# A change to a kernel

A Trainium2 kernel in raw Bass. Each change is traced through the code before it is run; then its result is given, and at the end why.

## The inputs

From the reference program:

~~~python
D_MODEL = 1024
BATCH = 1
SEQ = 2048
DEPTH = 1
DEC_BATCH = 1
DEC_SEQ = 64
PAST_LEN = 512
CHUNK = 64
EPS = 1e-6
GLA_HEADS = 4
GLA_DK = 64
GLA_DV = 128
GLA_KW = GLA_HEADS * GLA_DK
GLA_VW = GLA_HEADS * GLA_DV
GLA_RANK = 16
GLA_TAU = 16.0
POOL_WINDOWS = (2, 4, 8, 16)
POOL_GROUPS = 4
POOL_GW = 128
POOL_W = POOL_GROUPS * POOL_GW
POOL_BUF = 15
GDN_HEADS = 4
GDN_DK = 128
GDN_DV = 128
GDN_KW = GDN_HEADS * GDN_DK
GDN_VW = GDN_HEADS * GDN_DV
CONV_W = 4
GDN_CONV_CH = 2 * GDN_KW + GDN_VW
N_BRANCH = 3
SPLIT_SIZES = (GLA_KW, GLA_KW, GLA_VW, GLA_RANK, GLA_VW,
               POOL_W, POOL_W,
               GDN_CONV_CH, GDN_HEADS, GDN_HEADS, GDN_VW,
               N_BRANCH * D_MODEL)
D_IN = sum(SPLIT_SIZES)
kernel_name = 'hybrid_gla_pool_gdn_stream_step'
_drawn_inputs = setup_inputs
def setup_inputs(seed: int = 0) -> dict:
    key = jax.random.key(seed)
    ks = jax.random.split(key, 24)
    f32 = jnp.float32
    def nrm(k, shape, scale):
        return jax.random.normal(k, shape, f32) * scale
    dt = jnp.exp(jax.random.uniform(ks[21], (DEPTH, GDN_HEADS), f32, math.log(1e-3), math.log(1e-1)))
    return {
        'x_prompt': nrm(ks[0], (BATCH, SEQ, D_MODEL), 1.0),
        'x_sample': nrm(ks[1], (DEC_BATCH, DEC_SEQ, D_MODEL), 1.0),
        'state_gla': nrm(ks[2], (DEPTH, DEC_BATCH, GLA_HEADS, GLA_DK, GLA_DV), 0.3),
        'state_gdn': nrm(ks[3], (DEPTH, DEC_BATCH, GDN_HEADS, GDN_DK, GDN_DV), 0.1),
        'cache_gdn_conv': nrm(ks[4], (DEPTH, DEC_BATCH, CONV_W - 1, GDN_CONV_CH), 1.0),
        'cache_pool': nrm(ks[5], (DEPTH, DEC_BATCH, POOL_BUF, POOL_W), 1.0),
        'norm_pre': 1.0 + nrm(ks[6], (DEPTH, D_MODEL), 0.05),
        'w_in': nrm(ks[7], (DEPTH, D_MODEL, D_IN), D_MODEL ** -0.5),
        'gla_wf2': nrm(ks[8], (DEPTH, GLA_RANK, GLA_KW), GLA_RANK ** -0.5),
        'gla_bf': nrm(ks[9], (DEPTH, GLA_KW), 0.1),
        'gla_norm': 1.0 + nrm(ks[10], (DEPTH, GLA_VW), 0.05),
        'gla_wo': nrm(ks[11], (DEPTH, GLA_VW, D_MODEL), GLA_VW ** -0.5),
        'pool_w': nrm(ks[12], (DEPTH, POOL_GROUPS, POOL_GW, POOL_GW), POOL_GW ** -0.5),
        'pool_scale': 1.0 + nrm(ks[13], (DEPTH, POOL_W), 0.1),
        'pool_wo': nrm(ks[14], (DEPTH, POOL_W, D_MODEL), POOL_W ** -0.5),
        'gdn_conv': nrm(ks[15], (DEPTH, CONV_W, GDN_CONV_CH), CONV_W ** -0.5),
        'gdn_a_log': jnp.log(jax.random.uniform(ks[16], (DEPTH, GDN_HEADS), f32, 1.0, 16.0)),
        'gdn_dt_bias': dt + jnp.log(-jnp.expm1(-dt)),
        'gdn_norm': 1.0 + nrm(ks[17], (DEPTH, GDN_VW), 0.05),
        'gdn_wo': nrm(ks[18], (DEPTH, GDN_VW, D_MODEL), GDN_VW ** -0.5),
        'w_out': nrm(ks[19], (DEPTH, D_MODEL, D_MODEL), D_MODEL ** -0.5),
        'norm_post': 1.0 + nrm(ks[20], (DEPTH, D_MODEL), 0.05),
    }
def setup_inputs(seed=0):
    import zlib
    import numpy as np
    out = dict(_drawn_inputs(seed))
    spreads = {}
    factors = {}
    for name, (base, spread) in spreads.items():
        noise = np.random.default_rng([zlib.crc32(name.encode()), seed]).standard_normal(out[name].shape)
        drawn = base * np.exp(spread * noise) if base else spread * noise
        out[name] = jnp.asarray(drawn.astype(out[name].dtype))
    for name, factor in factors.items():
        out[name] = (out[name] * factor).astype(out[name].dtype)
    return out
~~~

## The kernel

This version passes the check below. Parts that the changes do not touch are left out, as marked.

~~~python
from contextlib import ExitStack
import concourse.bass as bass
from concourse import mybir
F32 = mybir.dt.float32
F32R = mybir.dt.float32r
ALU = mybir.AluOpType
ACT = mybir.ActivationFunctionType
P = 128
DM = 1024
KD = DM // P
NP_ = 2048
NS_ = 64
NT = NP_ + NS_
TILES = 6
TW = NT // TILES
HEADS = 4
CHUNKS = NP_ // P
# ... lines 18 to 21 left out
ROW = NT + 2 * 15
# ... lines 23 to 41 left out
HALF_TOKENS = NT // 2
# ... lines 43 to 82 left out
class ChunkInputs:
# ... lines 84 to 91 left out
    def at(self, a, b):
        return self.bytes[:, a:b]
    def load(self, sp, d, c, p, n=P):
        feat = d["feat"]
        sp.dma_start(self.inputs[:, p, :, 0:n], feat[:, R_GLA_K:R_END, bass.ds(c * P, n)]).then_inc(self.landed[p], 16)
        for half in range(2):
            rows = slice(HALF * half, HALF * half + HALF)
            sp.dma_start(self.q_pad[rows, p, half::2, 0:n],
                         feat[rows, R_GLA_Q:R_GLA_Q + 2, bass.ds(c * P, n)]).then_inc(self.landed[p], 16)
# ... lines 101 to 124 left out
MIDDLE = PROJ_TILES // 2
PROJ_W = 416
MIDDLE_PART = HALF_TOKENS - MIDDLE * PROJ_W
# ... lines 128 to 133 left out
class Halves:
# ... lines 135 to 140 left out
    def tile(self, k, t):
        if t == MIDDLE:
            at = self.starts[0] + k * HALF_TOKENS + MIDDLE * PROJ_W
            step = self.starts[1] - self.starts[0] - MIDDLE * PROJ_W
            return bass.AP(self.words[:, :].tensor, at, [[self.row, P], [step, 2], [1, MIDDLE_PART]])
        half, start = (0, t * PROJ_W) if t < MIDDLE else (1, MIDDLE_PART + (t - MIDDLE - 1) * PROJ_W)
# ... lines 147 to 168 left out
def project_phase(nc, d, hi, lo, consts, weights, first):
    with ExitStack() as ctx, Held(nc) as held:
        def sb(name, shape, dt=F32):
            return ctx.enter_context(nc.sbuf_tensor(name, shape, dt))
        def sem(name):
            return held.add(nc.alloc_semaphore(name))
        w_hi, w_lo = weights.hi, weights.lo
        rows = [0, 2 * ROW, 3 * ROW, 3 * ROW + 2 * SIG_W, 3 * ROW + 2 * SIG_W + 4 * P]
        X = first.at(rows[0], rows[1]).rearrange("p (s t) -> p s t", s=2)
        T = first.at(rows[1], rows[2])
# ... lines 179 to 182 left out
        IN = 4
        x_in = [X[:, 1, 0:DM], X[:, 1, DM:2 * DM], T[:, 0:DM], T[:, DM:2 * DM]]
        x_scaled = [Y[:, 0, 0:DM], Y[:, 0, DM:2 * DM]]
        gain = first.at(rows[2], rows[2] + DM)
# ... lines 187 to 203 left out
        gain_landed = sem("gain_landed")
        x_landed = [sem(f"x_landed{b}") for b in range(IN)]
# ... lines 206 to 249 left out
        with nc.Block() as block:
# ... lines 251 to 383 left out
            def _(act):
# ... lines 385 to 388 left out
                def statistics(t):
                    u, n = t % 2, norm_width(t)
                    act.wait_ge(x_landed[t % IN], (t // IN + 1) * 16)
# ... lines 392 to 394 left out
                    nc.scalar.activation(logs[:, u:u + 1], sums[:, u:u + 1], ACT.Ln, bias=eps[:, 0:1],
                                         scale=1.0 / DM).then_inc(logs_ready, 1)
# ... lines 397 to 495 left out
                def conv_sigmoid(j, p):
                    act.wait_ge(conv_ready, j + 1)
                    nc.scalar.activation(T[:, 0:NT], Y[:, p, 0:NT], ACT.Sigmoid).then_inc(conv_sig_ready, 1)
                def squares(j, p):
                    act.wait_ge(conv_silu_ready, j + 1)
                    nc.scalar.activation(T[:, 0:NT], Y[:, p, 0:NT], ACT.Square).then_inc(squares_ready, 1)
# ... lines 502 to 562 left out
            def _(dve):
                nc.vector.memset(eps[:, :], EPS).then_inc(eps_set, 1)
                def scale(t):
# ... lines 566 to 569 left out
                    nc.vector.scalar_tensor_tensor(x_scaled[t % 2][0:n], x_in[t % IN][0:n],
                                                   rstd[0:n, t % 2:t % 2 + 1], gain[0:n, :],
                                                   ALU.mult, ALU.mult).then_inc(scaled_ready, 1)
# ... lines 573 to 578 left out
                dve.wait_ge(gain_landed, 16)
# ... lines 580 to 595 left out
                nc.vector.scalar_tensor_tensor(T[g_rows, 0:NT], X[g_rows, 0, 0:NT], -1.0, X[g_rows, 0, 0:NT],
                                               ALU.mult, ALU.max).then_inc(dve_done, 1)
# ... lines 598 to 604 left out
                for c in range(CHUNKS + 1):
                    at = slice(c * P, c * P + (P if c < CHUNKS else NS_))
# ... lines 607 to 609 left out
                for b in range(2):
# ... lines 611 to 619 left out
                    nc.vector.scalar_tensor_tensor(X[:, 1, 0:NT], T[:, 0:NT], -1.0, T[:, 0:NT],
                                                   ALU.mult, ALU.max).then_inc(dve_done, 1)
# ... lines 622 to 624 left out
                def silu_block(f, m, p):
                    for t in range(PROJ_TILES):
                        dve.wait_ge(sig_ready, m * PROJ_TILES + (t + 1))
                        b = f - F_SILU
                        nc.vector.scalar_tensor_tensor(Y[:, p, span(t)], dense[:, (t + p) % 2, 0:width(t)],
                                                       column(small, b + S_ZNORM),
                                                       sig[:, (t + 1 - p) % 2, 0:width(t)],
                                                       ALU.mult, ALU.mult).then_inc(dve_free, 1)
# ... lines 633 to 648 left out
                def windows(g):
# ... lines 650 to 665 left out
                    step(nc.vector.scalar_tensor_tensor(
                        src[:, POOL_HALO:POOL_HALO + win - 1], src[:, POOL_HALO:POOL_HALO + win - 1],
                        float(win), consts[:, C_CNT:C_CNT + win - 1], ALU.mult, ALU.mult))
                    D = X[:, 1]
                    nc.vector.scalar_tensor_tensor(D[:, 0:NP_], src[:, POOL_HALO:POOL_HALO + NP_], 1.0 / win,
                                                   U[:, POOL_HALO:POOL_HALO + NP_], ALU.mult, ALU.subtract)
                    nc.vector.scalar_tensor_tensor(
                        D[:, NP_:NT], src[:, 2 * POOL_HALO + NP_:2 * POOL_HALO + NT], 1.0 / win,
                        U[:, 2 * POOL_HALO + NP_:2 * POOL_HALO + NT], ALU.mult,
                        ALU.subtract).then_inc(pool_d_ready, 1)
                def mapped(g):
                    if g >= 1:
                        dve.wait_ge(pool_stored, 16 * g)
                    for t in range(PROJ_TILES):
                        n = (2 + g) * PROJ_TILES + t
                        dve.wait_ge(side_ready, n + 1)
                        nc.vector.scalar_tensor_tensor(
                            Y[:, 1, span(t)], side[:, n % 2, 0:width(t)],
                            small[:, S_PSCALE + g:S_PSCALE + g + 1], Y[:, 0, span(t)],
                            ALU.mult, ALU.mult).then_inc(side_free, 1)
                for g in range(4):
# ... lines 687 to 690 left out
                    for t in range(PROJ_TILES):
                        next(steps_left, None)
                        dve.wait_ge(sig_ready, (8 + g) * PROJ_TILES + t + 1)
                        nc.vector.tensor_tensor(Y[:, 0, span(t)], dense[:, t % 2, 0:width(t)],
                                                sig[:, (t + g) % 2, 0:width(t)], ALU.mult).then_inc(dve_free, 1)
# ... lines 696 to 700 left out
                def conv(j, p, stored=None):
# ... lines 702 to 705 left out
                    tap(1, nc.vector.tensor_copy(X[:, p, CONV_HALO + NP_:2 * CONV_HALO + NP_],
                                                 conv_cache[:, bass.ds(j, 1), :].rearrange("p a b -> p (a b)")))
                    for s, end in ((0, CONV_HALO + NP_), (1, 2 * CONV_HALO + NT)):
                        nc.vector.tensor_copy(conv_out[:, s, bass.ds(j, 1), :].rearrange("p a b -> p (a b)"),
                                              X[:, p, end - CONV_HALO:end])
                    if stored is not None:
                        dve.wait_ge(qkv_stored[p], stored)
                    def w(i):
                        return small[:, bass.ds(j * 4 + (S_CONV + i), 1)]
                    runs = ((0, NP_, 0), (NP_, NT, CONV_HALO))
                    for i in range(4):
                        for a, b, off in runs:
                            src = X[:, p, a + off + i:b + off + i]
                            if i == 0:
                                ins = nc.vector.tensor_scalar(Y[:, p, a:b], src, w(0), None, ALU.mult)
                            else:
                                ins = nc.vector.scalar_tensor_tensor(Y[:, p, a:b], src, w(i), Y[:, p, a:b],
                                                                     ALU.mult, ALU.add)
# ... lines 724 to 727 left out
                def conv_silu(j, p, last=False):
                    dve.wait_ge(conv_sig_ready, j + 1)
                    ins = nc.vector.tensor_tensor(Y[:, p, 0:NT], Y[:, p, 0:NT], T[:, 0:NT], ALU.mult)
                    ins.then_inc(qkv_ready if last else conv_silu_ready, 1)
                def conv_norm(j, p):
                    dve.wait_ge(norm_ready, j + 1)
                    nc.vector.tensor_tensor(Y[:, p, 0:NT], Y[:, p, 0:NT], T[:, 0:NT],
                                            ALU.mult).then_inc(qkv_ready, 1)
# ... lines 736 to 759 left out
                nc.vector.memset(first.q_pad[HALF:P, :, 0::2, :], 0.0).then_inc(first.pad_set, 1)
            @block.sync
            def _(sp):
                def load_x(t):
# ... lines 764 to 771 stand in the diff
                    weights.load(sp, d, f, f)
                for t in range(IN, norm_tiles):
                    sp.wait_ge(scaled_ready, t - IN + 1)
                    load_x(t)
                sp.wait_ge(scaled_ready, norm_tiles)
# ... lines 777 to 794 left out
                def store(dst, row, ready, count, stored):
                    sp.wait_ge(ready, count)
                    sp.dma_start(dst, row).then_inc(stored, 16)
                load_next(0, 0)
                def copied(i, p):
                    load_next(i * 2 + (F_COPY + 1 - p), p)
                    sp.wait_ge(act_free, i * (2 * PROJ_TILES) + (A_COPY + 2 - p) * PROJ_TILES)
                    sp.dma_start(feat[:, bass.ds(i * 2 + (1 - p), 1)].rearrange("p a n -> p (a n)"),
# ... lines 803 to 806 left out
                store(feat[:, R_LOGF], T[:, 0:NT], logf_ready, 1, special_stored)
# ... lines 808 to 810 left out
                store(feat[:, R_LOGF + 1], T[:, 0:NT], logf_ready, 2, special_stored)
                store(feat[:, R_GB], X[:, 0, 0:NT], logf_ready, 2, special_stored)
# ... lines 813 to 816 left out
                with sp.Fori(0, 4) as i:
                    for p in (1, 0):
                        load_next(i * 2 + (F_SILU + 1 - p), p)
                        sp.wait_ge(dve_free, i * (2 * PROJ_TILES) + (2 - p) * PROJ_TILES)
                        sp.dma_start(feat[:, bass.ds(i * 2 + (R_GLA_Z + 1 - p), 1)]
                                     .rearrange("p a n -> p (a n)"), Y[:, p, 0:NT]) \
                            .then_inc(silu_stored[p], 16)
                for g in range(4):
                    load_next(F_POOL + 2 * g, 1)
                    if g >= 1:
                        store(outs[:, 3 + g], Y[:, 1, 0:NT], side_free, (2 + g) * PROJ_TILES, pool_stored)
                    load_next(F_POOL + 2 * g + 1, 0)
                store(outs[:, 7], Y[:, 1, 0:NT], side_free, 6 * PROJ_TILES, pool_stored)
                load_next(F_CONV, 1)
                load_next(F_CONV + 1, 0)
                with sp.Fori(0, 5) as i:
                    for p in (1, 0):
                        load_next(i * 2 + (F_CONV + 3 - p), p)
                        sp.wait_ge(qkv_ready, i * 2 + (2 - p))
                        sp.dma_start(feat[:, bass.ds(i * 2 + (R_GDN_Q + 1 - p), 1)]
# ... lines 837 to 839 left out
                store(feat[:, R_GDN_V + 2], Y[:, 1, 0:NT], qkv_ready, 11, qkv_stored[1])
                load_next(F_GATE + 1, 0)
                store(feat[:, R_GDN_V + 3], Y[:, 0, 0:NT], qkv_ready, 12, qkv_stored[0])
# ... lines 843 to 846 left out
                with sp.Fori(0, EARLY_GATES // 2 - 2) as i:
                    for p in (1, 0):
                        load_next(i * 2 + (F_GATE + 3 - p), p)
                        sp.wait_ge(act_free, i * (2 * PROJ_TILES) + (A_GATE + 2 - p) * PROJ_TILES)
                        sp.dma_start(gates[:, bass.ds(i * 2 + (1 - p), 1)].rearrange("p a n -> p (a n)"),
# ... lines 852 to 856 left out
                for n in range(EARLY_GATES - 4, EARLY_GATES - 1):
                    p = 1 - n % 2
                    store(gates[:, n], Y[:, p, 0:NT], act_free, (A_GATE + n + 1) * PROJ_TILES, gate_stored[p])
# ... lines 860 to 862 left out
                for a, b in ((0, 1), (2, 3), (4, 4)):
                    at = slice(span(a).start, span(b).stop)
                    store(gates[:, n, at], Y[:, 0, at], act_free, (A_GATE + n) * PROJ_TILES + b + 1, gate_stored[0])
# ... lines 866 to 869 left out
def chunk_phase(nc, d, consts, h_hi, h_lo, late, early_split, weights, first):
    TURNS = LEVELS - 2
    LEVEL_GROUPS = (range(0, 4), range(4, LEVELS))
    with ExitStack() as ctx, Held(nc) as held:
# ... lines 874 to 891 left out
        X = sb("X", [P, HEADS, HALF])
# ... lines 893 to 946 left out
        h_landed = [held.add(nc.alloc_semaphore(f"h_landed{t}")) for t in range(3)]
        h_good = [held.add(nc.alloc_semaphore(f"h_good{t}")) for t in range(3)]
# ... lines 949 to 952 left out
        gate_taken = held.add(nc.alloc_semaphore("gate_taken"))
# ... lines 954 to 966 left out
        def preload(eng, names):
            for name in names:
                if name in EARLY:
                    eng.sem_inc(S[name], 1)
        def half_of(h):
            return slice(64 * (h % 2), 64 * (h % 2) + 64)
        def levels_of(n):
            return n.bit_length() - 1
        with nc.Block() as block:
            @block.sync
            def _(sp):
                def load_rows(c, p, n=P):
                    g = feat[AT_G:AT_G + HEADS, R_GB, bass.ds(c * P, n)]
                    sp.dma_start(g_row[:, p, :, 0:n], g.rearrange("(a h) t -> a h t", a=1)
                                 .to_broadcast([P, HEADS, n])).then_inc(row_landed[p], 16)
# ... lines 982 to 984 left out
                def load_h(t):
                    cols = slice(t * TW, (t + 1) * TW)
                    for part, h in enumerate((h_hi, h_lo)):
                        sp.dma_start(h[:, :, cols].bitcast(F32), d["h_second"][:, part, :, cols]) \
# ... lines 989 to 994 stand in the diff
                        load_gate_w(c + 1, 0, next_half)
                    for T in range(TILES):
                        r, t = T // 3, T % 3
# ... lines 998 to 1003 stand in the diff
                                     .rearrange("p a n -> p (a n)"), gate_row[:, T % 2]) \
                            .then_inc(gate_stored[T % 2], 16)
                        if T == 0 and next_half is not None:
                            sp.wait_ge(gate_w_split, c * 2 + (F_LATE + 2))
                            load_gate_w(c + 1, 1, next_half)
                def store(c, n=P):
                    now(sp, "outg_ready", c)
# ... lines 1011 to 1016 stand in the diff
                    sp.sem_inc(gate_stored[q], 16)
# ... lines 1018 to 1025 stand in the diff
                with sp.Fori(0, CHUNKS // 4 - 1) as i:
                    for p in range(2):
                        gate_traffic(i * 2 + p, 0, 0)
                        outputs(i * 2 + p, p)
# ... lines 1030 to 1040 stand in the diff
                        outputs(i * 2 + p, p)
                gate_traffic(CHUNKS - 2, 1, 1)
                store(CHUNKS - 2)
                load(CHUNKS, 0, NS_)
                gate_traffic(CHUNKS - 1, 1, None)
                store(CHUNKS - 1)
# ... lines 1047 to 1058 left out
                for q in range(2):
                    sp.wait_ge(gate_stored[q], 16 * (LATE_GATES * TILES // 2 + 1))
                late.load_in_chunk_phase(sp, d)
                store(CHUNKS, NS_)
# ... lines 1063 to 1068 left out
            def per_chunk(eng, chunk, first_round=0):
# ... lines 1070 to 1073 left out
                sample = (CHUNKS, i + 1, 0, NS_)
# ... lines 1075 to 1079 left out
            def _(pe):
# ... lines 1081 to 1085 left out
                def parts(this, then):
# ... lines 1087 to 1091 left out
                    def gate_products(count):
                        count *= 3
                        for g in range(steps[0], 0 if sample else steps[0] + count):
                            T, k, part = g // (3 * KD), g // 3 % KD, g % 3
                            r, t = T // 3, T % 3
                            if g % (9 * KD) == 0:
                                pe.wait_ge(gate_w_split, c * 2 + (F_LATE + r + 1))
                            if k == 0 and part == 0:
                                pe.wait_ge(gate_taken, c * TILES + (T + 1))
                                pe.wait_ge(h_good[t], c + 1)
                            w = gate_w_lo if part == 2 else gate_w_hi
                            h = h_lo if part == 1 else h_hi
                            mm = matmul(gate_bank[:, T % 2, 0:TW], w[:, slot(r), k], h[:, k, t * TW:(t + 1) * TW],
# ... lines 1105 to 1277 left out
                one, two, sample = (CHUNKS - 2, i, 0, P), (CHUNKS - 1, i, 1, P), (CHUNKS, i + 1, 0, NS_)
# ... lines 1279 to 1284 left out
            def _(act):
# ... lines 1286 to 1297 left out
                def gates_out(c, t):
                    if isinstance(c, int) and c == CHUNKS:
                        return
                    act.wait_ge(gate_ready, c * TILES + (t + 1))
                    act.wait_ge(gate_stored[t % 2], c * (TILES // 2 * 16) + (t // 2 + 1) * 16)
                    copy(gate_row[:, t % 2], gate_bank[:, t % 2, 0:TW]).then_inc(gate_taken, 1)
# ... lines 1304 to 1325 left out
                def chunk(this, then):
# ... lines 1327 to 1358 left out
                    now(act, "U", c)
                    copy(U[0:n], ring[2][0:n]).then_inc(S["U_taken"], 1)
                    before(act, "outg_ready", c)
                    head_norm(c, n, 1, "Og", "rsg_ready")
                    before(act, "out_ready", c)
# ... lines 1364 to 1373 stand in the diff
            @block.gpsimd
            def _(pool):
                tt = nc.gpsimd.tensor_tensor
                def split_gate_w(c, r):
                    weights.split(nc, pool, c + (F_LATE + r) // 2, c * 2 + (F_LATE + r), slot(r))
                def queries(c, i, p, n):
# ... lines 1380 to 1382 left out
                    for l in range(levels_of(n)):
                        for b in range(2):
                            f = second_halves(F[:, l + 1, b:b + 1, 0:n], 1 << l)
                            tt(halves_packed(QF[:, l, 2 * b:2 * b + 2, 0:n // 2], 1 << l),
                               second_halves(q[:, 2 * b:2 * b + 2], 1 << l),
                               f.to_broadcast([P, 2] + list(f.shape[2:])), ALU.mult)
                    before(pool, "Og", c)
                    for b in range(2):
                        last = tt(q_state[:, 2 * b:2 * b + 2, 0:n], q[:, 2 * b:2 * b + 2],
                                  F[:, 0, b:b + 1, 0:n].to_broadcast([P, 2, n]), ALU.mult)
                    last.then_inc(S["QF_ready"], 1)
                def chunk(this, then):
# ... lines 1395 to 1399 left out
                    tt(att[0:n, :, 0:n], dec[0:n, :, 0:n],
                       upper[0:n, 0:n].rearrange("p (a b) -> p a b", a=1).to_broadcast([n, HEADS, n]),
                       ALU.mult).then_inc(S["att_masked"], 1)
                    now(pool, "e_row_ready", c)
                    before(pool, "outg_ready", c)
                    tt(k_dec[:, :, 0:n], I[:, R_GDN_K - R_GLA_K:R_GDN_K - R_GLA_K + 4, 0:n], e_row[:, :, 0:n],
                       ALU.mult).then_inc(S["k_dec_ready"], 1)
                    tt(q_dec[:, :, 0:n], I[:, R_GDN_Q - R_GLA_K:R_GDN_Q - R_GLA_K + 4, 0:n], e_row[:, :, 0:n],
                       ALU.mult).then_inc(S["q_dec_ready"], 1)
                    if gates:
                        pool.wait_ge(gate_ready, c * TILES + 3)
# ... lines 1411 to 1425 left out
                    if gates:
                        pool.wait_ge(gate_ready, c * TILES + TILES)
# ... lines 1428 to 1435 left out
            def _(dve):
                tt, stt, cp = nc.vector.tensor_tensor, nc.vector.scalar_tensor_tensor, nc.vector.tensor_copy
                def gate_sums(c, i, p, n):
# ... lines 1439 to 1441 left out
                    for b in range(2):
                        last = nc.vector.tensor_tensor_scan(F[:, 0, b, 0:n], ones[:, 0:n],
                                                            inputs[:, p, R_LOGF - R_GLA_K + b, 0:n],
                                                            0.0, ALU.mult, ALU.add)
# ... lines 1446 to 1455 left out
                def gate_diffs(c, i, p, n, levels):
                    now(dve, "b_ready", c)
                    sums = F[:, 0, :, 0:n]
                    for l in levels:
# ... lines 1460 to 1464 left out
                        middle = sums_l[:, :, :, s - 1:s].to_broadcast([P, 2, n // (2 * s), s])
# ... lines 1466 to 1478 left out
                def chunk(this, then, opening=False):
# ... lines 1480 to 1499 left out
                    tt(k_tok[0:n], ring[0][0:n], per_token(d_col[0:n]), ALU.mult).then_inc(S["kt_taken"], 1)
# ... lines 1501 to 1523 left out
                    def take_pairs(g):
                        b, first, last = g // 2, LEVEL_GROUPS[g % 2].start, min(LEVEL_GROUPS[g % 2].stop, L)
                        dve.wait_ge(pairs_ready, c * HEADS + g + 1)
                        tt(masked[0:n, 2 * b:2 * b + 2, first:last, 0:n // 2].rearrange("p h l t -> p l h t"),
                           pair_bank[0:n, 0:last - first, 0:n].rearrange("p l (h t) -> p l h t", h=2),
                           level_masks[0:n, first:last, 0:n // 2].rearrange("p l (a t) -> p l a t", a=1)
                           .to_broadcast([n, last - first, 2, n // 2]), ALU.mult).then_inc(pairs_masked, 1)
                    ahead = {4: range(0, 4), 5: range(4, LEVELS)}
                    for l in range(1, L):
# ... lines 1533 to 1543 left out
                        if l == 1:
                            now(dve, "diag", c)
                            tt(gla_att[0:n, :, 0:n], ring[0][0:n, :, 0:n], over_heads(ident[0:n, 0:n]),
                               ALU.mult).then_inc(S["diag_taken"], 1)
# ... lines 1548 to 1569 left out
                    tt(U[0:n], U[0:n], per_token(beta), ALU.mult).then_inc(S["U0_ready"], 1)
# ... lines 1571 to 1574 left out
                    def scale_outputs(name, which, ready):
                        now(dve, ready, c)
                        now(dve, name + "_squared", c)
                        tt(sq[which][0:n], ring[which][0:n], per_token(rstd[0:n, which]),
                           ALU.mult).then_inc(S[name + "_scaled"], 1)
                    def gate_outputs(name, which, z, done):
                        now(dve, name, c)
                        dve.wait_ge(out_stored if which == 0 else outg_stored, c * 16 + 16)
                        tt(out_sb[which][:, :, 0:n], ring[which][:, :, 0:n], I[:, z - R_GLA_K:z - R_GLA_K + 4, 0:n],
                           ALU.mult).then_inc(S[done], 1)
# ... lines 1585 to 1606 left out
                dve.sem_inc(pairs_masked, 1)
# ... lines 1608 to 1614 left out
class LateWeights:
# ... lines 1616 to 1618 left out
    def __init__(self, nc, held, offset):
        def at(name, shape):
# ... lines 1621 to 1644 left out
    def load_o(self, sp, d, t):
        sp.dma_start(self.o_raw[:, :, :], d["branch_out"][:, :, bass.ds(t * BT, BT)]).then_inc(self.o_landed, 16)
    def load_gates(self, sp, d, t, half):
        sp.dma_start(self.gate[:, half], d["gates"][:, half * 12:half * 12 + 12, bass.ds(t * BT, BT)]) \
            .then_inc(self.gate_landed[half], 16)
    def load_in_chunk_phase(self, sp, d):
# ... lines 1651 to 1653 left out
        for half in range(2):
            self.load_gates(sp, d, 0, half)
# ... lines 1656 to 1693 left out
def closing_phase(nc, d, late, early):
    K = 12
    LAST = TILES_B - 1
    with ExitStack() as ctx, Held(nc) as held:
        def sem(name):
            return held.add(nc.alloc_semaphore(name))
        def over(name, offset, shape, dt=F32):
            return nc.alloc_sbuf_tensor_at(name, shape, dt, offset=offset)
        BLOCK, PART, ROW = early.BLOCK, early.PART, 4 * DM
# ... lines 1703 to 1710 left out
        at = early.behind_weights
        prod = over("prod", at, [P, 2, 3, BT])
        part = over("part", at + 24 * BT, [P, 2, BT])
        merged = over("merged", at + 32 * BT, [P, 2, BT])
        stat = over("stat", at + 40 * BT, [P, 2, 6])
        eps = over("post_eps", at + 40 * BT + 64, [P, 1])
        assert at + 40 * BT + 96 <= early.behind_slot - 2 * PART
        o_raw, gate = late.o_raw, late.gate
        w_hi = over("wout_hi", hi_at, [P, KD, DM], F32R)
        w_lo = over("wout_lo", lo_at, [P, KD, DM], F32R)
        m_hi = over("m_hi", hi_at + KD * ROW, [P, 2, KD, P], F32R)
        m_lo = over("m_lo", lo_at + KD * ROW, [P, 2, KD, P], F32R)
        x_in = over("x_again", early.weights_at, [P, 2, DM])
        w_last = over("wout_last", late.gate_at, [P, DM])
        m_raw = over("m_raw", late.gate_at + ROW, [P, 2, KD, P])
        gain = over("post_gain", late.ring_at, [P, DM])
        squares = over("y_squares", late.ring_at + ROW, [P, DM])
        result = over("result", late.o_at, [P, 2, DM])
        normed = over("normed", late.o_at + 2 * ROW, [P, 2, DM])
        y = ctx.enter_context(nc.psum_tensor("y", [P, 2, 3, 512], F32))
        y_tok = ctx.enter_context(nc.psum_tensor("y_tok", [P, DM], F32))
        def tokens_bank(p):
            return y[:, 0, 0:2, :].rearrange("p a b -> p (a b)") if p else y_tok
# ... lines 1734 to 1741 left out
        gain_landed = sem("post_gain_landed")
        m_landed = [sem("m_landed0"), sem("m_landed1")]
        x_landed = [sem("x_again0"), sem("x_again1")]
        m_high, m_split = sem("m_high"), sem("m_split")
# ... lines 1746 to 1752 stand in the diff
            return slice(4 * b, 4 * b + 4)
        def w_raw(k):
            if k < late.FIRST:
                return late.w_out_first[:, k]
# ... lines 1757 to 1759 left out
        with nc.Block() as block:
            @block.sync
            def _(sp):
# ... lines 1763 to 1765 left out
                def store_merged(t, m):
                    sp.wait_ge(merged_ready, t * KD + (m + 1))
                    sp.dma_start(d["merged"][:, m, bass.ds(t * BT, BT)], merged[:, m % 2]) \
# ... lines 1769 to 1783 left out
                def load_m(t, p, n=P):
                    sp.dma_start(m_raw[:, p, :, 0:n], d["merged"][:, :, bass.ds(t * P, n)]).then_inc(m_landed[p], 16)
                def load_x(t, p, n=P):
                    x = d["x_prompt"][bass.ds(t * P, P), :] if n == P else d["x_sample"]
                    sp.dma_start(x_in[0:n, p], x).then_inc(x_landed[p], 16)
                def load_next_m(t, p, n=P):
# ... lines 1790 to 1798 stand in the diff
                with sp.Fori(1, LAST) as t:
                    tile(t)
                sp.wait_ge(o_split, TILES_B * 3)
                late.load_then(sp, d)
                for m in range(KD):
# ... lines 1804 to 1811 left out
                sp.dma_start(gain[:, :], d["norm_post"].to_broadcast([P, DM])).then_inc(gain_landed, 16)
# ... lines 1813 to 1817 left out
                with sp.Fori(0, CHUNKS // 2 - 1) as i:
                    for p in range(2):
                        load_next_m(i * 2 + (p + 2), p)
                        store(i * 2 + p, p)
                        load_x(i * 2 + (p + 2), p)
                load_next_m(CHUNKS, 0, NS_)
# ... lines 1824 to 1831 stand in the diff
                def weights_high(m):
                    act.wait_ge(late.wo_landed[m % 2], (m // 2 + 1) * 16)
                    nc.scalar.copy(wo_hi[m][:, :, :], late.wo_ring[:, m % 2]).then_inc(wo_high, 1)
                def o_part(t, b):
                    nc.scalar.copy(o_hi[b][:, :, :], o_raw[:, rows(b)]).then_inc(o_high, 1)
                def open_gates(t, half):
                    act.wait_ge(late.gate_landed[half], t * 16 + 16)
                    nc.scalar.activation(gate[:, half], gate[:, half], ACT.Sigmoid).then_inc(gates_open, 1)
# ... lines 1840 to 1863 left out
                def statistics(t, p, n):
                    act.wait_ge(tok_ready, t + 1)
                    if not (isinstance(t, int) and t < 2):
                        act.wait_ge(normed_ready, t - 1)
                    nc.scalar.activation(squares[0:n], tokens_bank(p)[0:n], ACT.Square,
                                         accum_out=stat[0:n, p, 0:1]).then_inc(sum_ready, 1)
                    act.wait_ge(sum_ready, t + 1)
                    nc.scalar.activation(stat[0:n, p, 1:2], stat[0:n, p, 0:1], ACT.Ln, bias=eps[0:n, 0:1],
                                         scale=1.0 / DM).then_inc(log_ready, 1)
# ... lines 1873 to 1884 left out
                with act.Fori(1, LAST) as t:
                    for half in range(2):
                        open_gates(t, half)
                    next_high(t)
                for half in range(2):
                    open_gates(LAST, half)
# ... lines 1891 to 1904 left out
                high(CHUNKS, CHUNKS // 2, 0, NS_)
                statistics(CHUNKS - 1, 1, P)
                statistics(CHUNKS, 0, NS_)
            @block.tensor
            def _(pe):
# ... lines 1910 to 1927 left out
                def token_tile(t, p, n):
                    pe.wait_ge(m_split, t + 1)
                    if isinstance(t, int) and t == 1:
                        pe.wait_ge(y_gated, TILES_B * KD - 1)
                    elif not (isinstance(t, int) and t < 2):
                        pe.wait_ge(normed_ready, t - 1)
                    for half in range(2):
                        cols = slice(half * 512, half * 512 + 512)
                        out = tokens_bank(p)[0:n, cols]
                        for k in range(KD):
                            if isinstance(t, int) and t == 0 and half == 0:
                                pe.wait_ge(w_split, k + 1)
                            nc.tensor.matmul(out, m_hi[:, p, k, 0:n], w_hi[:, k, cols], start=(k == 0), stop=False)
                            nc.tensor.matmul(out, m_hi[:, p, k, 0:n], w_lo[:, k, cols], start=False, stop=False)
                            mm = nc.tensor.matmul(out, m_lo[:, p, k, 0:n], w_hi[:, k, cols], start=False,
                                                  stop=(k == KD - 1))
                    mm.then_inc(tok_ready, 1)
# ... lines 1945 to 1947 left out
                token_tile(0, 0, P)
                token_tile(1, 1, P)
                token_tile(2, 0, P)
                token_tile(3, 1, P)
                with pe.Fori(1, CHUNKS // 4) as i:
                    for u in range(4):
                        token_tile(i * 4 + u, u % 2, P)
                token_tile(CHUNKS, 0, NS_)
            @block.vector
            def _(dve):
# ... lines 1958 to 1965 left out
                def gated(t, m, first=False):
# ... lines 1967 to 1972 left out
                    nc.vector.tensor_tensor(prod[:, m % 2], y[:, m % 2, :, 0:BT], g, ALU.mult).then_inc(y_gated, 1)
# ... lines 1974 to 1988 left out
                def norm(t, p, n):
                    v, vr, vrr, r, better = (stat[0:n, p, i:i + 1] for i in (0, 1, 3, 2, 4))
                    stt = nc.vector.scalar_tensor_tensor
                    dve.wait_ge(rstd_ready, t + 1)
                    nc.vector.tensor_scalar(v, v, 1.0 / DM, EPS, ALU.mult, ALU.add).then_inc(newton, 1)
                    dve.wait_ge(newton, t * 4 + 1)
                    stt(vr, v, -0.5, r, ALU.mult, ALU.mult).then_inc(newton, 1)
                    dve.wait_ge(newton, t * 4 + 2)
                    nc.vector.tensor_tensor(vrr, vr, r, ALU.mult).then_inc(newton, 1)
                    dve.wait_ge(newton, t * 4 + 3)
                    stt(better, vrr, 1.5, r, ALU.add, ALU.mult).then_inc(newton, 1)
# ... lines 2000 to 2005 stand in the diff
                low(0, 2)
                weights_low(1)
                for m in range(KD - 1):
                    if m == KD - 4:
                        dve.wait_ge(late.out_stored, 16 * (CHUNKS + 2))
# ... lines 2011 to 2029 left out
                dve.wait_ge(gain_landed, 16)
# ... lines 2031 to 2039 left out
                m_low(CHUNKS, 0, NS_)
                norm(CHUNKS - 1, 1, P)
                norm(CHUNKS, 0, NS_)
            @block.gpsimd
            def _(pool):
# ... lines 2045 to 2055 left out
                def token_tile(t, i, p, n):
                    pool.wait_ge(x_landed[p], i * 16 + 16)
                    if not (isinstance(t, int) and t < 2):
                        pool.wait_ge(stored[p], i * 16)
                    pool.wait_ge(normed_ready, t + 1)
                    nc.gpsimd.tensor_tensor(result[0:n, p], normed[0:n, p], x_in[0:n, p],
                                            ALU.add).then_inc(result_ready, 1)
                tile(0, first=True)
                with pool.Fori(1, TILES_B) as t:
                    tile(t)
                token_tile(0, 0, 0, P)
                token_tile(1, 0, 1, P)
# ... lines 2068 to 2074 stand in the diff
        late = LateWeights(nc, held, h_offset)
        with ExitStack() as ctx:
            def halves(context, names):
                offsets = []
                for name in names:
# ... lines 2080 to 2089 left out
            with ExitStack() as early:
# ... lines 2091 to 2093 left out
                hi, lo = (Halves(words, row, [(half[part] - h_offset) // 4 for half in (first_half, second_half)])
# ... lines 2095 to 2098 left out
def shape_constants():
# ... lines 2100 to 2108 left out
    for n in range(LEVELS):
# ... lines 2110 to 2113 left out
        m[:, M_PAIRS + n * HALF:M_PAIRS + (n + 1) * HALF] = low.T[:, i // s % 2 == 1]
    return c, m
def laid_out(x):
# ... lines 2117 to 2119 left out
    blocks = np.zeros((F_END, P, DM), np.float32)
    def put(f, cols):
        part = w[:, cols:cols + P]
        blocks[f] = part.reshape(KD, P, P).transpose(1, 0, 2).reshape(P, DM)
    special = np.zeros((DM, P), np.float32)
# ... lines 2125 to 2127 left out
    blocks[F_SPECIAL] = special.reshape(KD, P, P).transpose(1, 0, 2).reshape(P, DM)
# ... lines 2129 to 2137 left out
    for n in range(24):
        put(F_GATE + n, 4632 + (n % 3) * DM + (n // 3) * P)
    def columns(v, n):
        return np.ascontiguousarray(v.reshape(n, P).T)
    return {
        "x_prompt": x["x_prompt"][0], "x_sample": x["x_sample"][0], "norm_pre": x["norm_pre"],
# ... lines 2144 to 2158 left out
_OUTS = {
    "y_prompt": (NP_, DM), "y_sample": (NS_, DM),
# ... lines 2161 to 2191 left out
~~~

## The check

Each version is built for the chip and then run in the instruction-level simulator with its race detector on. The run must end, and the outputs must be finite and agree with the reference within bounds. A version can fail by a data race, a semaphore race, a deadlock, NaN or inf, wrong values, a read of memory that it has not written, or a refusal by the build. The simulator fills memory that was never written with NaN and refuses most reads of bytes that still belong to an earlier tile.

## Change 1, to the kernel above

~~~diff
--- before.py
+++ after.py
@@ -764,8 +764,8 @@
                     x = d["x_prompt"][t * P:(t + 1) * P, :] if t < CHUNKS else d["x_sample"]
                     sp.dma_start(x_in[t % IN][0:norm_width(t)], x).then_inc(x_landed[t % IN], 16)
                 load_x(0)
+                sp.dma_start(gain[:, :], d["norm_pre"].to_broadcast([P, DM])).then_inc(gain_landed, 16)
                 sp.dma_start(consts[:, :], d["consts"]).then_inc(consts_landed, 16)
-                sp.dma_start(gain[:, :], d["norm_pre"].to_broadcast([P, DM])).then_inc(gain_landed, 16)
                 for t in range(1, IN):
                     load_x(t)
                 for f in range(2):
@@ -989,6 +989,9 @@
                             .then_inc(h_landed[t], 16)
                 def load_gate_w(c, r, half):
                     weights.load(sp, d, c * 2 + (F_LATE + r - half * LATE_GATES), slot(r))
+                def good(t):
+                    sp.wait_ge(h_landed[t], 2 * 16)
+                    sp.sem_inc(h_good[t], CHUNKS // 2)
                 def gate_traffic(c, half, next_half, swap=False):
                     if next_half is not None:
                         sp.wait_ge(gate_w_split, c * 2 + (F_LATE + 1))
@@ -998,6 +1001,8 @@
                         if swap and r == 1:
                             sp.wait_ge(gate_ready, c * TILES + (T + 1))
                             load_h(t)
+                        if swap and T == TILES - 1:
+                            good(0)
                         sp.wait_ge(gate_taken, c * TILES + (T + 3))
                         sp.dma_start(gates[:, bass.ds(c * 2 + (EARLY_GATES + r - half * LATE_GATES), 1),
                                            half * HALF_TOKENS + t * TW:half * HALF_TOKENS + (t + 1) * TW]
@@ -1011,6 +1016,8 @@
                     sp.dma_start(outs[:, 0:4, bass.ds(c * P, n)], out_sb[1][:, :, 0:n]).then_inc(outg_stored, 16)
                     now(sp, "out_ready", c)
                     sp.dma_start(outs[:, 8:12, bass.ds(c * P, n)], out_sb[0][:, :, 0:n]).then_inc(out_stored, 16)
+                for t in range(3):
+                    sp.sem_inc(h_good[t], CHUNKS // 2)
                 sp.sem_inc(out_stored, 16)
                 sp.sem_inc(outg_stored, 16)
                 for q in range(2):
@@ -1018,8 +1025,6 @@
                 for c in range(2):
                     load_rows(c, c)
                 sp.dma_start(masks[:, :], d["masks"]).then_inc(masks_landed, 16)
-                for t in range(3):
-                    sp.sem_inc(h_good[t], CHUNKS // 2)
                 def outputs(c, p):
                     store(c)
                     load(c + 2, p)
@@ -1030,11 +1035,10 @@
                 gate_traffic(CHUNKS // 2 - 2, 0, 0)
                 outputs(CHUNKS // 2 - 2, 0)
                 gate_traffic(CHUNKS // 2 - 1, 0, 1, swap=True)
-                for t in range(3):
+                for t in range(1, 3):
                     if t == 2:
                         outputs(CHUNKS // 2 - 1, 1)
-                    sp.wait_ge(h_landed[t], 2 * 16)
-                    sp.sem_inc(h_good[t], CHUNKS // 2)
+                    good(t)
                 with sp.Fori(CHUNKS // 4, CHUNKS // 2 - 1) as i:
                     for p in range(2):
                         gate_traffic(i * 2 + p, 1, 1)
@@ -1364,10 +1368,10 @@
                     head_norm(c, n, 0, "O", "rs_ready")
                     gates_out(c, 4)
                     gates_out(c, 5)
+                act.sem_inc(gate_taken, 2)
                 use_log_exp_tables(nc)
                 act.wait_ge(eps_ready, 1)
                 preload(act, ACT_)
-                act.sem_inc(gate_taken, 2)
                 for step in (decay_rows, decay_diffs, decay_matrix, forget_gates):
                     step(*FIRST_CHUNK)
                 per_chunk(act, chunk)
@@ -1746,7 +1750,7 @@
         tok_ready = sem("y_tok_ready")
         sum_ready, log_ready, rstd_ready = sem("sum_ready"), sem("log_ready"), sem("post_rstd_ready")
         newton = sem("newton")
-        normed_ready, result_ready = sem("normed_ready"), sem("result_ready")
+        normed_ready, result_ready, last_ready = sem("normed_ready"), sem("result_ready"), sem("last_ready")
         stored = [sem("stored0"), sem("stored1")]
         eps_set = sem("post_eps_set")
         def rows(b):
@@ -1790,9 +1794,8 @@
                     sp.wait_ge(m_split, t - 1)
                     load_m(t, p, n)
                 def store(t, p, n=P):
-                    y_out = d["y_prompt"][bass.ds(t * P, P), :] if n == P else d["y_sample"]
                     sp.wait_ge(result_ready, t + 1)
-                    sp.dma_start(y_out, result[0:n, p]).then_inc(stored[p], 16)
+                    sp.dma_start(d["y_prompt"][bass.ds(t * P, P), :], result[0:n, p]).then_inc(stored[p], 16)
                 tile(0, first=True)
                 sp.wait_ge(wo_split, KD)
                 late.load_first(sp, d)
@@ -1824,8 +1827,11 @@
                 store(CHUNKS - 2, 0)
                 load_x(CHUNKS, 0, NS_)
                 store(CHUNKS - 1, 1)
-                store(CHUNKS, 0, NS_)
-                sp.wait_ge(stored[0], 16 * (CHUNKS // 2 + 1))
+                for half in range(2):
+                    at = slice(half * 512, half * 512 + 512)
+                    sp.wait_ge(last_ready, 1 + half)
+                    sp.dma_start(d["y_sample"][:, at], result[0:NS_, 0, at]).then_inc(stored[0], 16)
+                sp.wait_ge(stored[0], 16 * (CHUNKS // 2 + 2))
                 sp.wait_ge(stored[1], 16 * (CHUNKS // 2))
             @block.scalar
             def _(act):
@@ -2000,6 +2006,17 @@
                     dve.wait_ge(newton, t * 4 + 4)
                     if not (isinstance(t, int) and t < 2):
                         dve.wait_ge(result_ready, t - 1)
+                    if n < P:
+                        dve.wait_ge(x_landed[p], (CHUNKS // 2 + 1) * 16)
+                        dve.wait_ge(stored[p], CHUNKS // 2 * 16)
+                        for half in range(2):
+                            at = slice(half * 512, half * 512 + 512)
+                            nc.vector.scalar_tensor_tensor(normed[0:n, p, at], tokens_bank(p)[0:n, at], better,
+                                                           gain[0:n, at], ALU.mult, ALU.mult).then_inc(normed_ready, 1)
+                            dve.wait_ge(normed_ready, t + 1 + half)
+                            nc.vector.tensor_tensor(result[0:n, p, at], normed[0:n, p, at], x_in[0:n, p, at],
+                                                    ALU.add).then_inc(last_ready, 1)
+                        return
                     nc.vector.scalar_tensor_tensor(normed[0:n, p], tokens_bank(p)[0:n], better, gain[0:n],
                                                    ALU.mult, ALU.mult).then_inc(normed_ready, 1)
                 nc.vector.memset(eps[:, :], EPS).then_inc(eps_set, 1)
@@ -2068,7 +2085,6 @@
                 with pool.Fori(1, CHUNKS // 2) as i:
                     token_tile(i * 2, i, 0, P)
                     token_tile(i * 2 + 1, i, 1, P)
-                token_tile(CHUNKS, CHUNKS // 2, 0, NS_)
 def program(nc, d):
     with Held(nc) as held:
         h_offset = (nc.sbuf_base + 31) // 32 * 32
~~~

### Trace

1. The diff, hunk by hunk.
 - Project phase: the `gain` load is issued before the `consts` load; semaphores `gain_landed`, `consts_landed`.
 - Chunk phase, sync: a helper `good(t)` waits on `h_landed[t]` and adds 8 to `h_good[t]`; `good(0)` runs inside `gate_traffic(7, swap=True)` at T = 5; the later loop runs over t = 1, 2.
 - The initial `h_good` credits of 8 go ahead of `out_stored`/`outg_stored` credits, row loads and masks.
 - Scalar: `act.sem_inc(gate_taken, 2)` goes ahead of the table choice and the `eps_ready` wait.
 - Closing phase: new semaphore `last_ready`; `store` serves prompt tiles only; the sample is stored in two halves of 512 columns; the last wait on `stored[0]` becomes 16*(8+2).
 - Vector `norm`: for n < P it makes normed and result itself, in halves. GpSimd loses `token_tile(CHUNKS, ...)`.

2. Load order. `gain` and `consts` are different destinations with different semaphores, and each DMA keeps its increment of 16. `dve.wait_ge(gain_landed, 16)` counts only the gain DMA. The Trainium skill's DMA page says that issue order gives no completion order, and here no wait depends on one. Nothing between the two old positions touches `gain`.

3. Initial credits. Could `h_good[t] = 8` arrive before something it stood behind? The lines that it now precedes are `sem_inc`s and DMA starts; no `wait_ge` is printed between the two positions. So no condition is lost. PE waits `h_good[t] >= c + 1`, at most 8 for c = 0..7, as before.

4. `good(0)` at the swap, c = 7. T = 3: sync waits `gate_ready >= 46`, then `load_h(0)` starts two DMAs (hi and lo), each adding 16 to `h_landed[0]`. The value 46 means PE has finished T = 3, and T = 0 before it, the last uses of tile 0 of the first half. T = 4 does tile 1 after 47. T = 5 does tile 2 after 48, then `good(0)` waits `h_landed[0] >= 32` and takes `h_good[0]` from 8 to 16. Both DMAs together give exactly 32, so a partial landing cannot pass.

5. Does the earlier release let PE run too far? For c = 8, T = 0, PE needs `gate_w_split >= 16 + F_LATE + 1`, `gate_taken >= 49` and `h_good[0] >= 9`. `gate_taken` is 2 + copies, so 49 means 47 copies, chunk 7 through T = 4, which is the last user of `gate_bank[:, 0]`. The weight slot has its own wait. The bytes of h tile 0 have landed by step 4. The sync wait that formerly came first, `gate_taken >= 50` at T = 5, covers only `gate_row`, and it still stands before that store.

6. Could `good(0)` hang? It waits on DMAs already started on the same queue two trips earlier, which need nothing from PE. PE's chunk 7 needs `h_good` of 8 only. After it, `gate_taken >= 50` is met by ACT's copy of T = 5, whose `gate_stored[1]` wait counts earlier stores. No cycle.

7. Tiles 1 and 2: `for t in range(1, 3)` still runs `good(1)`, `outputs(7, 1)`, `good(2)`. Each `h_good[t]` totals 16, and the last chunk with gates, c = 15, needs 16. No tile is credited twice: the old loop's t = 0 is the one taken out.

8. `gate_taken` credit. It precedes only the table choice, the wait for the epsilon constant and the `preload` credits; the two `gate_bank` halves are not used by any printed ACT instruction before the first gate copy. Increments remain by ACT alone, credits first. Any unprinted user of these banks at the phase's start cannot be seen, but the `eps_ready` wait concerns a small constant.

9. Sample tile on Vector, t = 16, p = 0, n = 64. `newton >= 68` orders `better`. `result_ready >= 15` says GpSimd finished tile 14, so `normed` slot 0 is read out. The statistic chain (`tok_ready` 17, ACT, `rstd_ready` 17) puts PE's writes and ACT's reads of `y_tok` behind. The branch is chosen by n in Python, so the dynamic prompt tiles are unaffected, and the `return` skips the whole-width instruction.

10. Who wrote `x_in` slot 0? Even tiles 0..14 give 8 loads and `load_x(16)` a ninth; `x_landed[0] >= (8+1)*16 = 144` is all nine. That load is issued after `store(14)`, which waits `result_ready >= 15`, so GpSimd's read of tile 14 precedes the overwrite.

11. `result` slot 0: the stores of even tiles 0..14 add 8*16 = 128 to `stored[0]`; Vector waits for 128. Could the new half stores fill that count? They start only after `last_ready`, which is after the wait on Vector. So 128 is met only by the eight.

12. Within the two halves: `normed_ready` is 16 after tiles 0..15. Half 0 makes 17, and the wait is t+1+0 = 17; half 1 makes 18, wait 18. The Trainium skill's Vector page says same-engine read-after-write needs a semaphore; this wait gives it between `normed` and the add. The halves use columns 0:512 and 512:1024, disjoint.
 Other `normed_ready` waits are at most 16 (GpSimd tile 15; ACT and PE tile 16 need 15), so two extra increments disturb none.

13. Operands. The first instruction has one PSUM input (one 512-column bank of `y_tok`), `gain` and a [64,1] scalar in SBUF; the add has both inputs in SBUF starting at partition 0, so no quadrant mismatch. All fp32.

14. Final stores. `last_ready >= 1` then 2; each DMA reads `result[0:64, 0, at]` into `y_sample[:, at]`. `stored[0]` ends at 128 + 32 = 160 = 16*(8+2). `stored[1]` ends at 128.

15. Could the closing order stop? Sync: `store(14)`, `load_x(16)`, `store(15)` needs `result_ready` 16 from GpSimd tile 15, which needs `normed_ready` 16 from norm(15), issued before norm(16) on Vector. Norm(16) then needs `load_x(16)`, already issued. `store(CHUNKS)` was the only printed waiter on `result_ready` 17, and it is gone with the GpSimd call.

16. One semaphore more is allocated in the closing phase; the total is not printable from these lines, and 256 exist.

17. Weighing: no fault was found. The riskiest new access is Vector's write of `result` slot 0 over tile 14's outgoing data, closed by `dve.wait_ge(stored[p], CHUNKS // 2 * 16)`; next is the earlier release of h tile 0, closed by `sp.wait_ge(h_landed[t], 2 * 16)`. The forecast is a pass.

Verdict before the run: it passes the check (chance of passing: 93 in 100).

### Result

The version passed the check. It also gave the right result on a Trainium2 chip.

## Why change 1 passed

A near version failed with a semaphore race:

~~~text
SemaphoreRace: DVE (I-12205) increments semaphore 146:result_ready from 16 to 17 and is not ordered after SP (I-10608)'s wait for it >= 16, which can be met by Pool (I-12350) (incremented it to 16) and also by this update: on hardware the wait may pass after either.
~~~

From that version to this one:

~~~diff
--- before.py
+++ after.py
@@ -1751,5 +1751,5 @@
         sum_ready, log_ready, rstd_ready = sem("sum_ready"), sem("log_ready"), sem("post_rstd_ready")
         newton = sem("newton")
-        normed_ready, result_ready = sem("normed_ready"), sem("result_ready")
+        normed_ready, result_ready, last_ready = sem("normed_ready"), sem("result_ready"), sem("last_ready")
         stored = [sem("stored0"), sem("stored1")]
         eps_set = sem("post_eps_set")
@@ -1830,5 +1830,5 @@
                 for half in range(2):
                     at = slice(half * 512, half * 512 + 512)
-                    sp.wait_ge(result_ready, CHUNKS + 1 + half)
+                    sp.wait_ge(last_ready, 1 + half)
                     sp.dma_start(d["y_sample"][:, at], result[0:NS_, 0, at]).then_inc(stored[0], 16)
                 sp.wait_ge(stored[0], 16 * (CHUNKS // 2 + 2))
@@ -2016,5 +2016,5 @@
                             dve.wait_ge(normed_ready, t + 1 + half)
                             nc.vector.tensor_tensor(result[0:n, p, at], normed[0:n, p, at], x_in[0:n, p, at],
-                                                    ALU.add).then_inc(result_ready, 1)
+                                                    ALU.add).then_inc(last_ready, 1)
                         return
                     nc.vector.scalar_tensor_tensor(normed[0:n, p], tokens_bank(p)[0:n], better, gain[0:n],
~~~

The change could most easily have broken where Vector takes over the sample tile's add and must announce it. Here it does so with `.then_inc(last_ready, 1)`, and sync waits `sp.wait_ge(last_ready, 1 + half)`. Only Vector increments `last_ready` in the printed lines, in order, to 1 and 2.

In the near version both lines named `result_ready`. GpSimd brings that semaphore to 16 when tile 15's result is written, and `store(CHUNKS - 1, 1)` waits for `result_ready` of 16. Before the sample's add, Vector waits in `norm` for `rstd_ready` of 17, its own `newton` counts, `result_ready` >= 15 (tile 14 done), the `x_landed` and `stored` counts of slot 0, and its own `normed_ready`. None of these follows tile 15's add or the store's wait. Vector's add could therefore supply the sixteenth increment, and sync could send `result` slot 1 before GpSimd had written it.

The message says this: DVE I-12205's update is not ordered after SP I-10608's wait for >= 16, which Pool I-12350 or that update can meet. The rule, from the message, is that a wait must not be meetable by different unordered increments. With `last_ready` the counts are apart, and 16 on `result_ready` again means GpSimd's tile 15. The store of stale bytes on a chip is not run.

The trace in hindsight. Steps 11, 12 and 15 carry the closing phase: 8*16 = 128 for `stored[0]`, 17 and 18 for `normed_ready`, and `result_ready` 16 coming from GpSimd's tile 15. The trace did not state why `last_ready` is its own semaphore here: with `result_ready`, and Vector's waits as they are, Vector's increment could have met the wait for 16. That is the gap; step 11 asked the same question only of `stored[0]`. Recounted and right: 46 to 48 in step 4, 49 as 47 copies in step 5, 68 in step 9, 144 in step 10, 160 in step 14. Steps 8, 9 and 16 leaned on left-out lines; the pass settles their doubts for the simulator, and the correct chip run agrees.

To carry over. When a last tile's work moves to another engine, check whether its increments on a semaphore that the old engine still counts up could meet a wait meant for the old engine's last increment; if nothing orders them, add a wait that does, or make the count separate.
